# A change to a kernel

A Trainium2 kernel in raw Bass. Each change is traced through the code before it is run; then its result is given, and at the end why.

## The inputs

From the reference program:

~~~python
D_MODEL = 1024
BATCH = 1
SEQ = 256
DEPTH = 2
MEM_LEN = 256
RMS_EPS = 1e-6
ROPE_THETA = 500000.0
ROPE_FRACTION = 4
Q_BLOCK = 128
MOBA_HEADS = 6
MOBA_DIM = 64
MOBA_BLOCK = 256
MOBA_TOPK = 3
MOBA_Q_BLOCK = 64
DIFF_HEADS = 4
DIFF_QK_DIM = 32
DIFF_V_DIM = 64
SB_HEADS = 6
SB_DIM = 64
XATTN_HEADS = 4
XATTN_DIM = 128
MOBA_W = MOBA_HEADS * MOBA_DIM
DIFF_QK_W = DIFF_HEADS * 2 * DIFF_QK_DIM
DIFF_W = DIFF_HEADS * DIFF_V_DIM
SB_W = SB_HEADS * SB_DIM
D_MIX = MOBA_W + DIFF_W + SB_W
IN_SPLIT_SIZES = (MOBA_W, MOBA_W, MOBA_W, MOBA_W,
                  DIFF_QK_W, DIFF_QK_W, DIFF_W, DIFF_W,
                  SB_W, SB_W, SB_W, SB_W)
D_IN = 4 * MOBA_W + 2 * DIFF_QK_W + 2 * DIFF_W + 4 * SB_W
XATTN_W = XATTN_HEADS * XATTN_DIM
CONV_DIM = 512
CONV_WIDTH = 3
NSA_HEADS = 8
NSA_GROUPS = 2
HEADS_PER_GROUP = NSA_HEADS // NSA_GROUPS
HEAD_DIM = 64
ROT_DIM = HEAD_DIM // 4
CMP_BLOCK = 32
CMP_STRIDE = 16
CMP_HIDDEN = 256
SLC_BLOCK = 64
N_SELECT = 16
WINDOW = 512
def setup_inputs(seed=0):
    out = dict(first_inputs(seed))
    for name, value in second_inputs(seed + 1).items():
        if name != "x":
            out[name + "_2"] = value
    return out
def setup_inputs(seed=0):
    import zlib
    import numpy as np
    out = dict(_drawn_inputs(seed))
    spreads = {}
    factors = {'diff_lambda_q1': 5.779,
     'diff_head_norm_g': 3.618,
     'xattn_norm_g': 8.0,
     'mem_norm_g': 6.189,
     'mem_norm_2': 7.115,
     'cmp_pos_k_2': 58.595,
     'cmp_k_b1_2': 64.0,
     'cmp_v_b1_2': 64.0,
     'cmp_pos_v_2': 8.0,
     'cmp_k_w1_2': 3.673,
     'cmp_k_w2_2': 3.346}
    for name, (base, spread) in spreads.items():
        noise = np.random.default_rng([zlib.crc32(name.encode()), seed]).standard_normal(out[name].shape)
        drawn = base * np.exp(spread * noise) if base else spread * noise
        out[name] = __import__('jax').numpy.asarray(drawn.astype(out[name].dtype))
    for name, factor in factors.items():
        out[name] = (out[name] * factor).astype(out[name].dtype)
    return out
~~~

## The kernel

This version passes the check below. Parts that the changes do not touch are left out, as marked.

~~~python
import math
from contextlib import ExitStack
import numpy as np
import concourse.bass as bass
from concourse import mybir
F32 = mybir.dt.float32
BF16 = mybir.dt.bfloat16
F32R = mybir.dt.float32r
I32 = mybir.dt.int32
ALU = mybir.AluOpType
ACT = mybir.ActivationFunctionType
AX = mybir.AxisListType
P = 128
SEQ = 256
T = SEQ // P
D = 1024
KC = D // P
DEPTH = 2
# ... lines 19 to 23 left out
HD = 64
# ... lines 25 to 27 left out
D_FF = 2816
FC = D_FF // P
# ... lines 30 to 32 left out
CMP_L, CMP_STRIDE, CMP_HID = 32, 16, 256
NCMP = SEQ // CMP_STRIDE - 1
NPAD = NCMP + 1
# ... lines 36 to 40 left out
NB = 512
def cols_units(name, chunks, first=0):
# ... lines 43 to 82 left out
class Job:
    def __init__(self, bank, full, drained):
        self.bank = bank
# ... lines 86 to 96 stand in the diff
    def take_bank(self, b, full=None):
        self.uses[b] += 1
# ... lines 99 to 105 stand in the diff
def program(nc, ctx, A):
    def sb(name, shape, dt=F32):
# ... lines 108 to 110 left out
    bank = [ctx.enter_context(nc.psum_tensor(f"bank{i}", [P, NB], F32)) for i in range(8)]
# ... lines 112 to 115 left out
    rows = sb("rows", [P, T, D])
    attn = sb("attn", [P, T, D])
# ... lines 118 to 120 left out
    hT, memS, fS = (h_hi, h_lo), (m_hi, m_lo), (f_hi, f_lo)
# ... lines 122 to 131 left out
    sumsq4 = sb("sumsq4", [P, T, T])
    ms = sb("ms", [P, T])
    rstd = sb("rstd", [P, T])
# ... lines 135 to 139 left out
    def part(n):
# ... lines 141 to 168 left out
    gain_row = part(D)
# ... lines 170 to 214 left out
    full = [sem(f"bank{i}_full") for i in range(8)]
    drained = [sem(f"bank{i}_drained") for i in range(8)]
# ... lines 217 to 221 left out
    mem_hi = sem("memory_hi_ready")
    x_loaded = [sem(f"x_loaded{t}") for t in range(T)]
    mem_loaded, params_loaded, row_loaded, stored = map(
# ... lines 225 to 227 left out
    x_ready = sem("x_ready")
    sumsq_ready = sem("sumsq_ready")
# ... lines 230 to 232 left out
    memT_ready = sem("memT_ready")
# ... lines 234 to 251 left out
    ysum_part, ysum_done = sem("nsa_part_ready"), sem("nsa_part_added")
    bsum_part, bsum_done = sem("branch_part_ready"), sem("branch_part_added")
    u_ready = sem("conv_u_ready")
# ... lines 255 to 260 stand in the diff
    width_of = [u[2] * u[4] for _, u in plan_of]
    nth_split = np.cumsum([0 if x else 1 for x in is_raw]).tolist()
# ... lines 263 to 266 left out
    def release(n, event=None):
# ... lines 268 to 273 left out
    def plan_turn(n):
        jobs = take(n)
        for j in jobs:
            turns_hi[0] += 1
            j.hi = turns_hi[0]
        return jobs
# ... lines 280 to 282 left out
        jobs = take(n)
# ... lines 284 to 288 left out
        jobs = take(T)
# ... lines 290 to 293 left out
    def plan_attention(groups):
        n = sum(groups)
        S, PT, O, first = [], [], [], {}
# ... lines 297 to 309 left out
        jobs = dict(btw=btw, O=[], pv=pvs[0])
# ... lines 311 to 315 left out
        last = (ffn_out_used, outs[0] + FC)
        acc = [B.take_bank(b, last if b == 3 else None) for b in range(4)]
        inner, out_unit = [], []
# ... lines 319 to 330 left out
        B.at = 3
        return dict(acc=acc, inner=inner, base=base, out_unit=out_unit)
    def plan_layer1(l):
        J = {}
# ... lines 335 to 362 left out
    def plan_layer2(l):
        J = L2[l]
        if l == 0:
# ... lines 366 to 371 stand in the diff
        J["hT"] = plan_norm()
        J["q"] = plan_block(4)
# ... lines 374 to 386 left out
        J["cpT"] = take(1)
        J["conv"] += plan_cols(1)
# ... lines 389 to 405 stand in the diff
    mem1 = L1[0]["mem1"]
    mem2 = take(4)
    L2 = [{} for _ in range(DEPTH)]
    for l in range(DEPTH):
        plan_layer2(l)
    n_units = len(units)
    assert n_units == len(plan_of) == A["stream"].shape[0], (n_units, len(plan_of))
# ... lines 413 to 434 stand in the diff
    order += ["mem2"]
    for l in range(DEPTH):
        order += [("m", l, 0), ("m", l, 2), ("mixed", l), ("m", l, 4)]
    rows_at = {key: T * i for i, key in enumerate(order)}
# ... lines 439 to 447 left out
    small = [
# ... lines 449 to 474 left out
    def nsa_heads():
        out = []
        for chunk, slot in ((8, 3), (9, 5)):
            for h in range(NSA_H):
                g, j = h // HPG, h % HPG
                v0 = (2 * slot + g) * HD
                out.append(dict(q=qkT[64 * g:64 * g + 64, 4 + j, :], k=qkT[64 * g:64 * g + 64, chunk, :],
                                v=kv[:, :, v0:v0 + HD]))
# ... lines 483 to 488 stand in the diff
    PI_F = float(np.nextafter(np.float32(math.pi), np.float32(0)))
    def raw_drain(eng, job, v):
        wait_full(eng, job)
        tokens = bank[job.bank][0:HD, :].rearrange("p (g n two) -> p g n two", g=NSA_G, two=2)
        for odd in range(2):
            dst = cmp_raw[HD * odd:HD * odd + HD, 2 * v:2 * v + 2, :]
            if v == 0:
                ins = eng.activation(dst, tokens[:, :, :, odd], ACT.Copy)
            else:
                ins = eng.tensor_copy(dst, tokens[:, :, :, odd])
        ins.then_inc(drained[job.bank], 1)
    block = ctx.enter_context(nc.Block())
    @block.sync
# ... lines 502 to 511 stand in the diff
            sp.dma_start(raw[:, u % RAW, :], A["stream"][u]).then_inc(loaded[u % RAW], 16)
        for t in range(T):
            sp.wait_ge(x_ready, x_at(DEPTH - 1, 2) + t + 1)
            sp.dma_start(A["out"][t * P:(t + 1) * P, :], x[:, t, :]).then_inc(stored, 16)
        sp.wait_ge(stored, 16 * T)
    @block.tensor
    def _(pe):
# ... lines 519 to 528 left out
        def mark(mm, u):
            if units[u][0] is weights_used:
                mm.then_inc(weights_used, 1)
        def product(out, stat, mov, first, last):
# ... lines 533 to 539 stand in the diff
                    if c == 0:
                        wait_empty(pe, job)
# ... lines 542 to 547 stand in the diff
                    mark(mm, u)
                mm.then_inc(job.full[0], 1)
        def project_rows(jobs, src, nk, per_unit, width, turned_by=None):
            for step in range(nk // per_unit):
                u, w = next_unit()
                for t, job in enumerate(jobs):
                    if step == 0:
                        wait_empty(pe, job)
                    for kk in range(per_unit):
                        k = step * per_unit + kk
                        if turned_by and t == 0 and k % 2 == 0:
                            wait_drained(pe, turned_by[k // 2])
                        mm = product(bank[job.bank][:, 0:width], [part[:, k, t * P:(t + 1) * P] for part in src],
                                     [part[:, kk * width:(kk + 1) * width] for part in w], k == 0, k == nk - 1)
                    if k == nk - 1:
                        mm.then_inc(job.full[0], 1)
                mark(mm, u)
        def turn(jobs, src):
            for i, job in enumerate(jobs):
                wait_empty(pe, job)
                for c in range(2):
                    for t in range(T):
                        mm = pe.transpose(bank[job.bank][:, c * SEQ + t * P:c * SEQ + (t + 1) * P],
                                          src(2 * i + c, t), ident[:, :])
                mm.then_inc(job.full[0], 1)
        def turn_rows(jobs, key):
            for t in range(T):
                pe.wait_ge(rows_ready, rows_at[key] + t + 1)
                for i, job in enumerate(jobs):
                    if t == 0:
                        wait_empty(pe, job)
                    for c in range(2):
                        mm = pe.transpose(bank[job.bank][:, c * SEQ + t * P:c * SEQ + (t + 1) * P],
# ... lines 581 to 595 left out
        def attention(J, heads, causal_heads):
            n = J["n"]
            for i in range(n + 3):
                if i < n:
# ... lines 600 to 609 left out
                    else:
                        for t in range(T):
                            mm = pe.matmul(out[:, t * SEQ:(t + 1) * SEQ], h["q"][:, t * P:(t + 1) * P],
                                           h["k"], start=True, stop=True)
                    mm.then_inc(job.full[0], 1)
                if 2 <= i < n + 2:
# ... lines 616 to 622 left out
                    if causal_heads:
                        mm = pe.transpose(out[:, SEQ:SEQ + P], p[:, SEQ + P:2 * SEQ], ident[:, :])
                    else:
                        pe.transpose(out[:, SEQ:SEQ + P], p[:, P:SEQ], ident[:, :])
                        mm = pe.transpose(out[:, SEQ + P:2 * SEQ], p[:, SEQ + P:2 * SEQ], ident[:, :])
                    mm.then_inc(job.full[0], 1)
                if i >= 3:
                    i3 = i - 3
                    g = max(k for k, s in enumerate(J["starts"]) if s <= i3)
                    first = i3 == J["starts"][g]
# ... lines 633 to 637 left out
                    weighted_sum(bank[job.bank][:, c0:c0 + 2 * v.shape[2]], probsT[:, i3 % 3, :], v,
                                 first, causal_heads).then_inc(pv_done, 1)
        def swiglu(J, turned_by):
            for pair in range(FC // 2 + 1):
                if pair < FC // 2:
                    project_cols(J["inner"][2 * pair:2 * pair + 2], hT, None if pair else turned_by)
                if not pair:
                    continue
# ... lines 646 to 660 stand in the diff
            if l == 0:
# ... lines 662 to 672 stand in the diff
            project_rows(J["qk"][0:2], hT, KC, 2, NB)
            project_rows(J["qk"][2:4], hT, KC, 2, NB)
            project_rows(J["qk"][4:6], hT, KC, 4, 256)
            wait_drained(pe, *J["s"])
            for h in range(SB_H):
# ... lines 678 to 681 left out
                pe.matmul(bank[job.bank][:, SEQ:384], k[:, P:SEQ], q[:, P:SEQ], start=True,
                          stop=True).then_inc(job.full[0], 1)
# ... lines 684 to 689 left out
            for h in range(SB_H):
# ... lines 691 to 697 left out
                pe.matmul(out[:, SEQ:384], later[:, :], l1m[:, h, SEQ:384], start=False, stop=True,
                          skip_group_check=True).then_inc(job.full[0], 1)
# ... lines 700 to 718 left out
            wait_drained(pe, *J["xk"])
# ... lines 720 to 722 left out
            wait_drained(pe, *J["xatt"]["O"])
            turn(J["xoT"], lambda c, t: attn[:, t, c * P:(c + 1) * P])
            project_rows(J["xo"][0:2], hT, 4, 2, NB, J["xoT"])
            project_rows(J["xo"][2:4], hT, 4, 2, NB)
# ... lines 727 to 734 stand in the diff
                project_rows(J["mv"][0:2], memS, KC, 4, 256)
            project_rows(J["mv"][2:4], memS, KC, 4, 256)
            turn_rows(J["hT"], ("m", l, 2))
            project_rows(J["q"], hT, KC, 2, NB, J["hT"])
# ... lines 739 to 741 left out
            for v, job in enumerate(J["crT"]):
                wait_empty(pe, job)
                for g in range(NSA_G):
                    for t in range(T):
                        mm = pe.transpose(bank[job.bank][0:HD, g * SEQ + t * P:g * SEQ + (t + 1) * P],
                                          kv[:, t, v * P + g * HD:v * P + (g + 1) * HD], ident[:, :])
                mm.then_inc(job.full[0], 1)
# ... lines 749 to 752 left out
            for v in range(2):
                for step in range(4):
                    u, w = next_unit()
                    for mm_ in range(4):
                        m = 4 * step + mm_
                        mm = pe.matmul(bank[job.bank][0:2 * NCMP, v * CMP_HID:(v + 1) * CMP_HID],
# ... lines 759 to 766 left out
            for a in range(4):
                mm = pe.transpose(bank[job.bank][:, 2 * NCMP * a:2 * NCMP * (a + 1)],
# ... lines 769 to 792 left out
            for g, job in enumerate(J["cs"]):
                wait_empty(pe, job)
                for t in range(T):
                    for j in range(HPG):
                        c0 = (t * HPG + j) * NPAD
                        mm = pe.matmul(bank[job.bank][:, c0:c0 + NPAD],
                                       qkT[64 * g:64 * g + 64, j, t * P:(t + 1) * P],
                                       kcT[64 * g:64 * g + 64, :], start=True, stop=True)
                mm.then_inc(job.full[0], 1)
# ... lines 802 to 805 left out
            for t in range(T):
                mm = pe.transpose(bank[job.bank][:, t * P:(t + 1) * P],
                                  cs[:, t * NSA_H:(t + 1) * NSA_H, :].rearrange("p h n -> p (h n)"), ident[:, :])
            mm.then_inc(job.full[0], 1)
            project_cols(J["conv"][5:6], hT)
            wait_drained(pe, job)
            for t, job in enumerate(J["co"]):
                wait_empty(pe, job)
                pe.matmul(bank[job.bank][:, :], cmp_pT[:, t, :], vbd[:, :, :].rearrange("p h d -> p (h d)"),
                          start=True, stop=True).then_inc(job.full[0], 1)
            wait_drained(pe, *J["qkT"])
            attention(J["att"], nsa_heads(), True)
            wait_drained(pe, *J["mk"])
# ... lines 819 to 828 stand in the diff
                for b in range(3):
# ... lines 830 to 842 stand in the diff
                project_rows(L2[l + 1]["mv"][0:2], memS, KC, 4, 256)
# ... lines 844 to 851 left out
    def _(pool):
# ... lines 853 to 857 left out
        def select(t, pattern, base, mult, fill, op=ALU.is_ge):
# ... lines 859 to 976 left out
    def _(act):
# ... lines 978 to 988 left out
        def keep_up(last, ahead=2):
            while next_split[0] <= min(last + ahead, n_units - 1):
                u = next_split[0]
                next_split[0] += 1
                if is_raw[u]:
                    continue
                act.wait_ge(loaded[u % RAW], 16 * (u // RAW + 1))
                if split_free(u):
                    act.wait_ge(*split_free(u))
                slot, n = (nth_split[u] - 1) % SPLIT, width_of[u]
                act.activation(w_hi[:, slot, 0:n], raw[:, u % RAW, 0:n], ACT.Copy).then_inc(weights_hi, 1)
        def square_sums(src, wait_rows=None):
            for t in range(T):
                if wait_rows:
                    wait_rows(t)
                act.activation(rows[:, t, :], src[:, t, :], ACT.Square,
                               accum_out=sumsq[:, t:t + 1]).then_inc(sumsq_ready, 1)
        def copied(jobs, dst, factors):
            for i, job in enumerate(jobs):
                if i % 2 == 0:
                    b = bank[job.bank]
                    drain(job, [(dst[:, 2 * i + c, :], b[:, c * SEQ:(c + 1) * SEQ], factors(2 * i + c))
                                for c in range(2)])
        def turned(jobs, dst, factor):
            for i, job in enumerate(jobs):
                wait_full(act, job)
                if isinstance(factor, float):
                    ins = act.activation(dst[0][:, 2 * i:2 * i + 2, :], bank[job.bank][:, :], ACT.Copy, scale=factor)
                else:
                    for c in range(2):
                        ins = act.activation(dst[0][:, 2 * i + c, :], bank[job.bank][:, c * SEQ:(c + 1) * SEQ],
# ... lines 1020 to 1031 stand in the diff
            for i, job in enumerate(J["S"]):
                act.wait_ge(max_ready, base + i + 1)
# ... lines 1034 to 1036 left out
                for t in range(T):
                    n = P if causal_heads and t == 0 else SEQ
                    ins = act.activation(probs[:, i % 3, t * SEQ:t * SEQ + n], b[:, t * SEQ:t * SEQ + n],
# ... lines 1040 to 1050 stand in the diff
                if j >= 2 and j % 2 == 0:
                    keep_up(J["out_unit"][j - 3] if j > 2 else job.last - 2)
                keep_up(job.last)
                wait_full(act, job)
                if j >= 2:
# ... lines 1056 to 1062 stand in the diff
            if l == 0:
                keep_up(-1, 3)
                act.wait_ge(params_loaded, N_SMALL)
            else:
                keep_up(J["xk"][0].last)
                drain(J["xk"][0], [(xkT[:, 0:2, :], bank[J["xk"][0].bank][:, :], 1.0)])
# ... lines 1069 to 1073 left out
            else:
                keep_up(J["xk"][1].last)
                drain(J["xk"][1], [(xkT[:, 2:4, :], bank[J["xk"][1].bank][:, :], 1.0)])
# ... lines 1077 to 1154 left out
        def after_x(l, i):
            return lambda t: act.wait_ge(x_ready, x_at(l, i) - T + t + 1)
# ... lines 1157 to 1165 left out
        def layer2(l):
# ... lines 1167 to 1170 left out
            if l == 0:
                memory_keys(J["mk"])
            else:
# ... lines 1174 to 1180 stand in the diff
                memory_values(J["mv"][0:2], 0)
            memory_values(J["mv"][2:4], 1)
            turned(J["hT"], hT, gained(4, l))
# ... lines 1184 to 1205 left out
            act.activation(cmp_rows[0:2 * NCMP, :], bank[job.bank][0:2 * NCMP, :], ACT.Copy).then_inc(
                drained[job.bank], 1)
# ... lines 1208 to 1213 left out
            ins.then_inc(drained[job.bank], 1)
# ... lines 1215 to 1229 left out
            drain(J["cpT"][0], [(cmp_pT[:, :, :], bank[J["cpT"][0].bank][:, 0:SEQ], 1.0)])
            keep_up(J["conv"][5].last, 3)
# ... lines 1232 to 1239 stand in the diff
                    wait_full(act, job)
                    if n >= 2:
                        wait_drained(act, J["br"][2 * n - 4 + t])
                    act.activation(merge[:, n % 2, t, :], bank[job.bank][:, :], ACT.Tanh,
                                   scale=0.5).then_inc(drained[job.bank], 1)
                keep_up(J["br"][2 * n].last)
            wait_full(act, J["br"][-1])
            keep_up(J["br"][-1].last, 3)
            turned(J["mT"], hT, 0.5)
# ... lines 1249 to 1264 stand in the diff
        memory_hi(mem2, 5, 0, L1[DEPTH - 1]["xv"][-1])
        square_sums(x, lambda t: wait_x1(act, DEPTH, 0, t))
# ... lines 1267 to 1269 left out
    def _(ve):
# ... lines 1271 to 1279 left out
        def drain(job, pieces):
# ... lines 1281 to 1283 left out
            ins.then_inc(drained[job.bank], 1)
        next_split = [0]
        def keep_up(last, ahead=2):
            while next_split[0] <= min(last + ahead, n_units - 1):
                u = next_split[0]
                next_split[0] += 1
                if is_raw[u]:
                    continue
                slot, n = (nth_split[u] - 1) % SPLIT, width_of[u]
                ve.wait_ge(weights_hi, nth_split[u])
                ve.tensor_tensor(w_lo[:, slot, 0:n], raw[:, u % RAW, 0:n], w_hi[:, slot, 0:n].bitcast(F32),
                                 ALU.subtract).then_inc(weights_split, 1)
        def copied(jobs, dst, factors):
            for i, job in enumerate(jobs):
                if i % 2 == 1:
                    b = bank[job.bank]
                    drain(job, [(dst[:, 2 * i + c, :], b[:, c * SEQ:(c + 1) * SEQ], factors(2 * i + c))
                                for c in range(2)])
        def turned(jobs, dst, factor):
            for i, job in enumerate(jobs):
                ve.wait_ge(turn_hi, job.hi)
                if isinstance(factor, float):
                    hi, lo = (part[:, 2 * i:2 * i + 2, :].rearrange("p c n -> p (c n)") for part in dst)
                    ins = ve.scalar_tensor_tensor(out=lo, in0=bank[job.bank][:, :], scalar=factor,
                                                  in1=hi.bitcast(F32), op0=ALU.mult, op1=ALU.subtract)
                else:
                    for c in range(2):
                        ins = ve.scalar_tensor_tensor(
                            out=dst[1][:, 2 * i + c, :], in0=bank[job.bank][:, c * SEQ:(c + 1) * SEQ],
                            scalar=factor(2 * i + c), in1=dst[0][:, 2 * i + c, :].bitcast(F32), op0=ALU.mult,
# ... lines 1314 to 1325 stand in the diff
            ve.wait_ge(sumsq_ready, sq[n] - T + t + 1)
            ve.tensor_scalar(ms[:, t:t + 1], sumsq[:, t:t + 1], 1.0 / D, EPS, ALU.mult, ALU.add).then_inc(ms_ready, 1)
            ve.wait_ge(rstd_ready, T * n + t + 1)
        def normalise(n, src):
            for t in range(T):
# ... lines 1331 to 1351 stand in the diff
                keep_up(job.last)
                wait_full(ve, job)
                ve.tensor_tensor(xs, bank[job.bank][:, :], xs, ALU.add).then_inc(drained[job.bank], 1)
        def attention(J, causal_heads, put, aside=None):
            n = J["n"]
            for i in range(n + 3):
                if i < n:
                    wait_full(ve, J["S"][i])
                    ve.tensor_reduce(negmax[:, i, :], bank[J["S"][i].bank][:, :].rearrange("p (t n) -> p t n", t=T),
                                     AX.X, ALU.max, negate=True).then_inc(max_ready, 1)
# ... lines 1362 to 1369 left out
                for g, s0 in enumerate(J["starts"]):
                    s1 = s0 + J["groups"][g]
                    if i - 3 == s1 - 1:
                        wait_full(ve, J["O"][g])
# ... lines 1374 to 1379 left out
        def put_plain(c_of):
            def put(g, s0, s1, job):
                n = s1 - s0
                c0, dst, width = c_of(g)
# ... lines 1384 to 1418 left out
        def tables():
# ... lines 1420 to 1436 left out
            ve.tensor_reduce(lam_dot[:, :, :], lam_prod[:, :, :, :], AX.X, ALU.add).then_inc(lam_ready, 1)
        def hidden(J, base):
            for j in range(FC):
# ... lines 1440 to 1448 left out
                link(ve.scalar_tensor_tensor(out=h, in0=th, scalar=1.0, in1=b[:, 0:SEQ], op0=ALU.add,
                                             op1=ALU.mult))
                link(ve.scalar_tensor_tensor(out=h, in0=h, scalar=0.5, in1=b[:, SEQ:2 * SEQ],
                                             op0=ALU.mult, op1=ALU.mult))
# ... lines 1453 to 1459 stand in the diff
            if l == 0:
                keep_up(-1, 3)
                ve.wait_ge(params_loaded, N_SMALL)
# ... lines 1463 to 1560 left out
        def layer2(l):
            J = L2[l]
            normalise(norm2(l, 0), x)
            if l == 0:
                for job in J["mk"]:
                    keep_up(job.last)
                keep_up(J["mk"][1].last, 3)
            else:
# ... lines 1569 to 1575 stand in the diff
                memory_values(J["mv"][0:2], 0)
            memory_values(J["mv"][2:4], 1)
            turned(J["hT"], hT, gained(4, l))
# ... lines 1579 to 1589 left out
            def conv_product(c):
# ... lines 1591 to 1593 left out
                ve.tensor_tensor(convT[:, c, 2:SEQ + 2], bank[job.bank][:, SEQ:2 * SEQ], utmp[:, c % 2, :],
                                 ALU.mult).then_inc(drained[job.bank], 1)
# ... lines 1596 to 1644 left out
            def conv_step(i):
                if i == 0:
                    wait_drained(ve, *J["conv"])
                if i < 12:
                    w, c = divmod(i, 4)
                    src, f = convT[:, c, w:w + SEQ], conv_w[:, l, w, c:c + 1]
# ... lines 1651 to 1665 left out
            for t, job in enumerate(J["co"]):
                wait_full(ve, job)
                ve.tensor_tensor(attn[:, t, 0:NSA_W].rearrange("p (h d) -> p h d", h=NSA_H),
                                 bank[job.bank][:, :].rearrange("p (h d) -> p h d", h=NSA_H),
                                 gate_of(0)[:, t].unsqueeze(2).broadcast_to([P, NSA_H, HD]),
                                 ALU.mult).then_inc(drained[job.bank], 1)
            wait_drained(ve, *J["co"])
            def put_nsa(g, s0, s1, job):
# ... lines 1674 to 1676 left out
                ve.tensor_tensor(by_head(rows[:, :, g * 4 * HD:(g + 1) * 4 * HD], 4, HD),
                                 bank[job.bank][:, :].rearrange("p (h t d) -> p h t d", h=4, t=T),
                                 over_dims(gsc[:, s0:s1, :], 4, HD), ALU.mult).then_inc(drained[job.bank], 1)
                wait_drained(ve, job)
# ... lines 1681 to 1687 stand in the diff
                    keep_up(J["merge"][2 * n].last)
                    for t in range(T):
                        job = J["br"][2 * n + t]
# ... lines 1691 to 1694 left out
                        dst = rows[:, t, cols] if b == 0 else attn[:, t, 0:NB]
                        ve.scalar_tensor_tensor(out=dst, in0=merge[:, n % 2, t, :], scalar=1.0,
                                                in1=bank[job.bank][:, :], op0=ALU.add,
                                                op1=ALU.mult).then_inc(drained[job.bank], 1)
                        if b:
                            wait_drained(ve, job)
                            ins = ve.tensor_tensor(rows[:, t, cols], rows[:, t, cols], dst, ALU.add)
                            if n == 5:
# ... lines 1703 to 1722 stand in the diff
        memory_lo(DEPTH + 1, 5, 0)
        ve.wait_ge(row_loaded, 16)
        for t in range(T):
            mean(final, t)
            ve.scalar_tensor_tensor(out=x[:, t, :], in0=x[:, t, :], scalar=rstd[:, t:t + 1], in1=gain_row,
                                    op0=ALU.mult, op1=ALU.mult).then_inc(x_ready, 1)
# ... lines 1729 to 1768 left out
        w, order = table[name]
# ... lines 1770 to 1819 left out
~~~

## The check

Each version is built for the chip and then run in the instruction-level simulator with its race detector on. The run must end, and the outputs must be finite and agree with the reference within bounds. A version can fail by a data race, a semaphore race, a deadlock, NaN or inf, wrong values, a read of memory that it has not written, or a refusal by the build. The simulator fills memory that was never written with NaN and refuses most reads of bytes that still belong to an earlier tile.

## Change 1, to the kernel above

~~~diff
--- before.py
+++ after.py
@@ -86,11 +86,13 @@
         self.full = full
         self.drained = drained
         self.last = None
+        self.also = None
         self.hi = None
 class Banks:
     def __init__(self, full, drained):
         self.full_sem, self.drained_sem = full, drained
         self.fulls, self.uses, self.at = [0] * 8, [0] * 8, 0
+        self.also = {}
     def take(self, among=8, base=0, full=None):
         self.at += 1
         return self.take_bank(base + self.at % among, full)
@@ -99,7 +101,12 @@
         if full is None:
             self.fulls[b] += 1
             full = (self.full_sem[b], self.fulls[b])
-        return Job(b, full, self.uses[b])
+        job = Job(b, full, self.uses[b])
+        job.also = self.also.pop(b, None)
+        return job
+    def read_twice(self, jobs, event):
+        for job in jobs:
+            self.also[job.bank] = event
 def build(nc, args):
     with ExitStack() as ctx:
         program(nc, ctx, args)
@@ -255,6 +262,17 @@
     conv_split = sem("conv_branch_split")
     nsag_ready = sem("nsa_gate_tanh_ready")
     dsum_ready, dpow_ready = sem("diff_ms_ready"), sem("diff_rstd_ready")
+    mem1_norm = 1
+    def norm1(l, i):
+        return 0 if (l, i) == (0, 0) else 1 + 2 * l + i
+    mem2_norm = 1 + 2 * DEPTH
+    final = mem2_norm + 1
+    def norm2(l, i):
+        return final + 1 + 6 * l + i
+    sq = []
+    for n in range(norm2(DEPTH, 0)):
+        post = n > final and (n - final - 1) % 2 == 1
+        sq.append((sq[-1] if sq else 0) + (2 * T if post else T))
     B = Banks(full, drained)
     plan_of = all_units()
     is_raw = [u[0].startswith("cmp_") for _, u in plan_of]
@@ -366,6 +384,7 @@
             J["mk"] = plan_cols(2)
         J["hT1"] = plan_norm()
         J["ffn1"] = plan_ffn()
+        B.read_twice(J["ffn1"]["acc"], (sumsq_ready, sq[norm2(l, 1)]))
         if l == 0:
             J["mv"] = plan_block(2)
         J["mv"] += plan_block(2)
@@ -389,17 +408,20 @@
         J["co"] = take(2)
         J["att"] = plan_attention([4, 4, 4, 4])
         J["matt"] = plan_attention([2, 2])
-        J["yT"] = plan_turn(4)
         J["merge"], J["br"] = [], []
-        for _ in range(6):
+        for n in range(6):
             J["merge"] += plan_block(4)
             J["br"] += plan_block(2)
+            if n == 0:
+                J["yT"] = plan_turn(4)
         J["mT"] = plan_turn(4)
         J["out"] = plan_block(4) + plan_block(4)
+        B.read_twice(J["out"], (sumsq_ready, sq[norm2(l, 3)]))
         if l + 1 < DEPTH:
             L2[l + 1]["mk"] = plan_cols(2)
         J["hT2"] = plan_norm()
         J["ffn2"] = plan_ffn()
+        B.read_twice(J["ffn2"]["acc"], (sumsq_ready, sq[norm2(l, 5)]))
         if l + 1 < DEPTH:
             L2[l + 1]["mv"] = plan_block(2)
     L1 = [plan_layer1(l) for l in range(DEPTH)]
@@ -413,22 +435,13 @@
     def wait_empty(pe, job):
         if job.drained > 1:
             pe.wait_ge(drained[job.bank], job.drained - 1)
+        if job.also:
+            pe.wait_ge(*job.also)
     def wait_full(eng, job):
         eng.wait_ge(*job.full)
     def wait_drained(eng, *jobs):
         for job in jobs:
             eng.wait_ge(drained[job.bank], job.drained)
-    mem1_norm = 1
-    def norm1(l, i):
-        return 0 if (l, i) == (0, 0) else 1 + 2 * l + i
-    mem2_norm = 1 + 2 * DEPTH
-    final = mem2_norm + 1
-    def norm2(l, i):
-        return final + 1 + 6 * l + i
-    sq = []
-    for n in range(norm2(DEPTH, 0)):
-        post = n > final and (n - final - 1) % 2 == 1
-        sq.append((sq[-1] if sq else 0) + (2 * T if post else T))
     order = [("n", 0, 0), "mem1", ("merged", 0), ("n", 0, 1)]
     for l in range(1, DEPTH):
         order += [("n", l, 0), ("merged", l), ("n", l, 1)]
@@ -483,6 +496,8 @@
         return out
     def memory_heads(xqT):
         return [dict(q=xqT[:, h, :], k=xkT[:, h, :], v=xv[:, :, XD * h:XD * h + XD]) for h in range(X_H)]
+    BY_TILE = [(0, 0), (1, 0), (0, 1), (1, 1)]
+    BY_COLUMNS = [(0, 0), (0, 1), (1, 0), (1, 1)]
     CONSTS = 21
     TWO_PI = (6.28125, float(np.float32(2 * math.pi - 6.28125)),
               2 * math.pi - 6.28125 - float(np.float32(2 * math.pi - 6.28125)))
@@ -502,10 +517,10 @@
     def _(sp):
         for t in range(T):
             sp.dma_start(x[:, t, :], A["x"][t * P:(t + 1) * P, :]).then_inc(x_loaded[t], 16)
+        for dst, src in small:
+            sp.dma_start(dst, src).then_inc(params_loaded, 16)
         for u in range(n_units):
             if u == 2:
-                for dst, src in small:
-                    sp.dma_start(dst, src).then_inc(params_loaded, 16)
                 sp.dma_start(attn[:, :, :], A["mem"].rearrange("(t p) n -> p t n", p=P)).then_inc(mem_loaded, 16)
             if u >= RAW:
                 sp.wait_ge(*raw_free(u - RAW))
@@ -533,7 +548,9 @@
             pe.matmul(out, stat[0], mov[0], start=first, stop=False)
             pe.matmul(out, stat[0], mov[1], start=False, stop=False)
             return pe.matmul(out, stat[1], mov[0], start=False, stop=last)
-        def project_cols(jobs, src, turned_by=None):
+        def memory_chunk(n, k):
+            pe.wait_ge(memT_ready, (n - 1) * KC // 2 + k // 2 + 1)
+        def project_cols(jobs, src, turned_by=None, memory=None):
             for job in jobs:
                 for c in range(2):
                     u, w = next_unit()
@@ -542,6 +559,8 @@
                     for k in range(KC):
                         if turned_by and k % 2 == 0:
                             wait_drained(pe, turned_by[k // 2])
+                        if memory and k % 2 == 0:
+                            memory_chunk(memory, k)
                         mm = product(bank[job.bank][:, c * SEQ:(c + 1) * SEQ],
                                      [part[:, k * P:(k + 1) * P] for part in w],
                                      [part[:, k, :] for part in src], k == 0, k == KC - 1)
@@ -646,15 +665,16 @@
                 for j in (2 * pair - 2, 2 * pair - 1):
                     u, w = next_unit()
                     wait_drained(pe, J["inner"][j])
-                    for c in range(2):
-                        for t in range(T):
-                            job = J["acc"][2 * c + t]
-                            if j == 0:
-                                wait_empty(pe, job)
-                            mm = product(bank[job.bank][:, :], [part[:, j % 4, t * P:(t + 1) * P] for part in fS],
-                                         [part[:, c * NB:(c + 1) * NB] for part in w], j == 0, j == FC - 1)
-                            if j == FC - 1 and (c, t) != (1, 1):
-                                mm.then_inc(job.full[0], 1)
+                    tiles = [(c, t) for t in range(T) for c in range(2)] if j == FC - 1 else [
+                        (c, t) for c in range(2) for t in range(T)]
+                    for c, t in tiles:
+                        job = J["acc"][2 * c + t]
+                        if j == 0:
+                            wait_empty(pe, job)
+                        mm = product(bank[job.bank][:, :], [part[:, j % 4, t * P:(t + 1) * P] for part in fS],
+                                     [part[:, c * NB:(c + 1) * NB] for part in w], j == 0, j == FC - 1)
+                        if j == FC - 1 and (c, t) != (1, 1):
+                            mm.then_inc(job.full[0], 1)
                     mm.then_inc(ffn_out_used, 1)
         def layer1(l):
             J = L1[l]
@@ -662,11 +682,9 @@
                 turn_rows(J["hT"], ("n", l, 0))
                 project_cols(J["s"], hT, J["hT"])
                 turn_rows(mem1, "mem1")
-                pe.wait_ge(memT_ready, l + 1)
-                project_cols(J["xk"], memS)
+                project_cols(J["xk"], memS, memory=l + 1)
             else:
-                pe.wait_ge(memT_ready, l + 1)
-                project_cols(J["xk"][0:1], memS)
+                project_cols(J["xk"][0:1], memS, memory=l + 1)
                 turn_rows(J["hT"], ("n", l, 0))
                 project_cols(J["xk"][1:2], memS)
                 project_cols(J["s"], hT, J["hT"])
@@ -727,8 +745,7 @@
         def layer2(l):
             J = L2[l]
             if l == 0:
-                pe.wait_ge(memT_ready, DEPTH + l + 1)
-                project_cols(J["mk"], memS)
+                project_cols(J["mk"], memS, memory=DEPTH + l + 1)
             turn_rows(J["hT1"], ("m", l, 0))
             swiglu(J["ffn1"], J["hT1"])
             if l == 0:
@@ -819,10 +836,6 @@
             wait_drained(pe, *J["mv"])
             wait_drained(pe, *J["qmem"])
             attention(J["matt"], memory_heads(xqT2), False)
-            pe.wait_ge(ysum_done, 4 * (l + 1))
-            wait_drained(pe, *J["matt"]["O"])
-            turn(J["yT"], lambda c, t: attn[:, t, c * P:(c + 1) * P])
-            wait_drained(pe, *J["yT"])
             wait_drained(pe, *J["conv"])
             pe.wait_ge(conv_split, l + 1)
             for c in range(2):
@@ -830,13 +843,17 @@
                     n = 2 * (3 * c + b)
                     project_rows(J["merge"][n:n + 2], hT, KC, 2, NB)
                     src = fS if b == 0 else [part[:, 4 * b - 4:4 * b, :] for part in memS]
-                    project_rows(J["br"][n:n + 2], src, 4, 2, NB)
+                    project_rows(J["br"][n:n + 2], src, 4, 2, NB,
+                                 J["yT"][2 * b - 2:2 * b] if b and not c else None)
+                    if n == 0:
+                        pe.wait_ge(ysum_done, 4 * (l + 1))
+                        wait_drained(pe, *J["matt"]["O"])
+                        turn(J["yT"], lambda c, t: attn[:, t, c * P:(c + 1) * P])
             turn_rows(J["mT"], ("mixed", l))
             project_rows(J["out"][0:2], hT, KC, 2, NB, J["mT"])
             project_rows(J["out"][2:4], hT, KC, 2, NB)
             if l + 1 < DEPTH:
-                pe.wait_ge(memT_ready, DEPTH + l + 2)
-                project_cols(L2[l + 1]["mk"], memS)
+                project_cols(L2[l + 1]["mk"], memS, memory=DEPTH + l + 2)
             turn_rows(J["hT2"], ("m", l, 4))
             swiglu(J["ffn2"], J["hT2"])
             if l + 1 < DEPTH:
@@ -1020,12 +1037,13 @@
                                              ACT.Copy, scale=factor(2 * i + c))
                 ins.then_inc(turn_hi, 1)
         def memory_hi(mem_jobs, which, l, last_read):
-            wait_drained(act, *mem_jobs)
             if last_read is not None:
                 wait_full(act, last_read)
             for c in range(KC):
+                wait_drained(act, mem_jobs[c // 2])
                 ins = act.activation(m_hi[:, c, :], memnT[:, c, :], ACT.Copy, scale=gain_cols[:, which, l, c:c + 1])
-            ins.then_inc(mem_hi, 1)
+                if c % 2 == 1:
+                    ins.then_inc(mem_hi, 1)
         def gained(which, l):
             return lambda c: gain_cols[:, which, l, c:c + 1]
         def softmax_numerators(J, causal_heads, base):
@@ -1040,11 +1058,12 @@
                                          ACT.Exp, bias=negmax[:, i, t:t + 1],
                                          accum_out=rowsum[:, i, t:t + 1])
                 ins.then_inc(drained[job.bank], 1)
-        def post_squares(jobs):
-            for j, job in enumerate(jobs):
+        def post_squares(jobs, which):
+            for c, t in which:
+                job = jobs[2 * c + t]
                 wait_full(act, job)
-                act.activation(rows[:, j % 2, (j // 2) * NB:(j // 2 + 1) * NB], bank[job.bank][:, :], ACT.Square,
-                               accum_out=sumsq4[:, j % 2, j // 2:j // 2 + 1]).then_inc(sumsq_ready, 1)
+                act.activation(attn[:, t, c * NB:(c + 1) * NB], bank[job.bank][:, :], ACT.Square,
+                               accum_out=sumsq4[:, t, c:c + 1]).then_inc(sumsq_ready, 1)
         def tanh_gates(J, base):
             for j in range(FC):
                 job = J["inner"][j]
@@ -1056,7 +1075,7 @@
                     wait_drained(act, J["inner"][j - 2])
                 act.activation(ffn_th[:, j % 2, 0:SEQ], bank[job.bank][:, 0:SEQ], ACT.Tanh,
                                scale=0.5).then_inc(ffn_th_ready, 1)
-            keep_up(J["out_unit"][-1], 3)
+            keep_up(J["out_unit"][-1])
         def layer1(l):
             J = L1[l]
             square_sums(x, lambda t: wait_x1(act, l, 0, t))
@@ -1174,7 +1193,7 @@
                 memory_values(J["mv"][0:2], 0)
             turned(J["hT1"], hT, gained(3, l))
             tanh_gates(J["ffn1"], 2 * FC * l)
-            post_squares(J["ffn1"]["acc"])
+            post_squares(J["ffn1"]["acc"], BY_TILE)
             keep_up(J["ffn1"]["out_unit"][-1], 4)
             square_sums(x, after_x(l, 1))
             if l == 0:
@@ -1232,8 +1251,9 @@
             drain(J["conv"][5], [(bT[:, 2 * SEQ:4 * SEQ], bank[J["conv"][5].bank][:, :], 1.0)])
             softmax_numerators(J["att"], True, 18 * DEPTH + 20 * l)
             softmax_numerators(J["matt"], False, 18 * DEPTH + 20 * l + 16)
-            turned(J["yT"], memS, 1.0)
             for n in range(6):
+                if n == 1:
+                    turned(J["yT"], memS, 1.0)
                 for t in range(T):
                     job = J["merge"][2 * n + t]
                     keep_up(job.last)
@@ -1249,16 +1269,18 @@
             keep_up(J["out"][0].last)
             if l + 1 < DEPTH:
                 memory_hi(mem2, 5, l + 1, J["br"][-1])
-            wait_full(act, J["out"][1])
+            keep_up(J["out"][0].last, 3)
+            post_squares(J["out"], BY_COLUMNS[0:2])
             keep_up(J["out"][2].last)
-            post_squares(J["out"])
+            post_squares(J["out"], BY_COLUMNS[2:4])
             keep_up(J["out"][2].last, 4 if l + 1 < DEPTH else 3)
             square_sums(x, after_x(l, 2))
             if l + 1 < DEPTH:
                 memory_keys(L2[l + 1]["mk"])
             turned(J["hT2"], hT, gained(6, l))
             tanh_gates(J["ffn2"], 2 * FC * l + FC)
-            post_squares(J["ffn2"]["acc"])
+            post_squares(J["ffn2"]["acc"], BY_TILE)
+            keep_up(J["ffn2"]["out_unit"][-1], 3)
         for l in range(DEPTH):
             layer1(l)
         copied(mem2, memnT, lambda c: 1.0)
@@ -1314,12 +1336,13 @@
                             op1=ALU.subtract)
                 ins.then_inc(drained[job.bank], 1)
         def memory_lo(n, which, l):
-            ve.wait_ge(mem_hi, n)
             for c in range(KC):
+                ve.wait_ge(mem_hi, (n - 1) * KC // 2 + c // 2 + 1)
                 ins = ve.scalar_tensor_tensor(out=m_lo[:, c, :], in0=memnT[:, c, :],
                                               scalar=gain_cols[:, which, l, c:c + 1],
                                               in1=m_hi[:, c, :].bitcast(F32), op0=ALU.mult, op1=ALU.subtract)
-            ins.then_inc(memT_ready, 1)
+                if c % 2 == 1:
+                    ins.then_inc(memT_ready, 1)
         def gained(which, l):
             return lambda c: gain_cols[:, which, l, c:c + 1]
         def mean(n, t):
@@ -1331,21 +1354,27 @@
                 mean(n, t)
                 ve.tensor_scalar(rows[:, t, :], src[:, t, :], rstd[:, t:t + 1], None,
                                  ALU.mult).then_inc(rows_ready, 1)
-        def post_norm(n, jobs, factor, row):
-            ve.wait_ge(row_loaded, 16 * row)
+        def times_gain(jobs, which):
+            for c, t in which:
+                job = jobs[2 * c + t]
+                wait_full(ve, job)
+                ve.tensor_tensor(rows[:, t, c * NB:(c + 1) * NB], bank[job.bank][:, :],
+                                 gain_row[:, c * NB:(c + 1) * NB], ALU.mult).then_inc(drained[job.bank], 1)
+        def post_norm(n, jobs, factor, order):
+            done = 2 if order is BY_COLUMNS else 0
+            first = 3 if order is BY_COLUMNS else 2
+            times_gain(jobs, order[done:first])
             for t in range(T):
-                ve.wait_ge(sumsq_ready, sq[n] - T + t + 1)
+                ve.wait_ge(sumsq_ready, sq[n] - 2 * T + (first if t == 0 else 2 * T))
                 link(ve.tensor_tensor(ms[:, t:t + 1], sumsq4[:, t, 0:1], sumsq4[:, t, 1:2], ALU.add))
                 ve.tensor_scalar(ms[:, t:t + 1], ms[:, t:t + 1], 1.0 / (D * factor * factor),
                                  EPS / (factor * factor), ALU.mult, ALU.add).then_inc(ms_ready, 1)
+                if t == 0:
+                    times_gain(jobs, order[first:])
                 ve.wait_ge(rstd_ready, T * n + t + 1)
-                for c in range(2):
-                    job = jobs[2 * c + t]
-                    ve.scalar_tensor_tensor(out=rows[:, t, c * NB:(c + 1) * NB], in0=bank[job.bank][:, :],
-                                            scalar=rstd[:, t:t + 1], in1=gain_row[:, c * NB:(c + 1) * NB],
-                                            op0=ALU.mult, op1=ALU.mult).then_inc(drained[job.bank], 1)
                 wait_drained(ve, jobs[t], jobs[2 + t])
-                ve.tensor_tensor(x[:, t, :], x[:, t, :], rows[:, t, :], ALU.add).then_inc(x_ready, 1)
+                ve.scalar_tensor_tensor(out=x[:, t, :], in0=rows[:, t, :], scalar=rstd[:, t:t + 1], in1=x[:, t, :],
+                                        op0=ALU.mult, op1=ALU.add).then_inc(x_ready, 1)
         def add_to_x(jobs, c=0):
             for j, job in enumerate(jobs):
                 xs = x[:, j % 2, (j // 2 + c) * NB:(j // 2 + c + 1) * NB]
@@ -1453,7 +1482,7 @@
                 link(ve.tensor_copy(f_hi[:, j % 4, :], h))
                 ve.tensor_tensor(f_lo[:, j % 4, :], h, f_hi[:, j % 4, :].bitcast(F32),
                                  ALU.subtract).then_inc(drained[job.bank], 1)
-            keep_up(J["out_unit"][-1], 3)
+            keep_up(J["out_unit"][-1])
         def layer1(l):
             J = L1[l]
             normalise(norm1(l, 0), x)
@@ -1569,7 +1598,8 @@
                 memory_values(J["mv"][0:2], 0)
             turned(J["hT1"], hT, gained(3, l))
             hidden(J["ffn1"], 2 * FC * l)
-            post_norm(norm2(l, 1), J["ffn1"]["acc"], 0.5, 3 * l + 2)
+            ve.wait_ge(row_loaded, 16 * (3 * l + 2))
+            post_norm(norm2(l, 1), J["ffn1"]["acc"], 0.5, BY_TILE)
             keep_up(J["ffn1"]["out_unit"][-1], 4)
             normalise(norm2(l, 2), x)
             if l == 0:
@@ -1681,7 +1711,6 @@
                 ve.engine_nop().then_inc(ysum_part, 1)
             attention(J["att"], True, put_nsa, conv_step)
             attention(J["matt"], False, put_plain(lambda g: (NSA_W + 2 * XD * g, attn, XD)))
-            turned(J["yT"], memS, 1.0)
             for c in range(2):
                 for b in range(3):
                     n = 3 * c + b
@@ -1703,20 +1732,30 @@
                                 ins.then_inc(rows_ready, 1)
                             else:
                                 link(ins)
+                    if n == 0:
+                        turned(J["yT"], memS, 1.0)
             keep_up(J["br"][-1].last, 3)
             turned(J["mT"], hT, 0.5)
             keep_up(J["out"][0].last)
             if l + 1 < DEPTH:
                 memory_lo(DEPTH + l + 2, 5, l + 1)
-            keep_up(J["out"][2].last, 3)
-            post_norm(norm2(l, 3), J["out"], 1.0, 3 * l + 3)
-            keep_up(J["out"][2].last, 4 if l + 1 < DEPTH else 3)
+            keep_up(J["out"][0].last, 3)
+            ve.wait_ge(row_loaded, 16 * (3 * l + 3))
+            times_gain(J["out"], BY_COLUMNS[0:2])
+            keep_up(J["out"][2].last)
+            post_norm(norm2(l, 3), J["out"], 1.0, BY_COLUMNS)
+            if l + 1 < DEPTH:
+                keep_up(J["out"][2].last, 4)
             normalise(norm2(l, 4), x)
             if l + 1 < DEPTH:
                 keep_up(L2[l + 1]["mk"][1].last, 3)
+            else:
+                keep_up(J["out"][2].last, 3)
             turned(J["hT2"], hT, gained(6, l))
             hidden(J["ffn2"], 2 * FC * l + FC)
-            post_norm(norm2(l, 5), J["ffn2"]["acc"], 0.5, 3 * l + 4)
+            ve.wait_ge(row_loaded, 16 * (3 * l + 4))
+            post_norm(norm2(l, 5), J["ffn2"]["acc"], 0.5, BY_TILE)
+            keep_up(J["ffn2"]["out_unit"][-1], 3)
         for l in range(DEPTH):
             layer1(l)
         copied(mem2, memnT, lambda c: 1.0)
~~~

### Trace

1. Diff inventory.
- `Job.also`, `Banks.also` and `read_twice` give the next job of a bank an extra wait; `sq` and the norm indices move up.
- Three `read_twice` calls cover `ffn1.acc`, `out` and `ffn2.acc`.
- `yT` is planned and run after merge/br 0.
- `small` DMAs come ahead of the weight-unit DMAs, right after the x loads.
- `mem_hi` and `memT_ready` count four per norm.
- The last SwiGLU unit runs tile by tile.
- `post_squares` writes junk to `attn` instead of `rows`.
- `post_norm` multiplies by the gain before rstd is known, through `times_gain`.
- Several `keep_up` distances change.

2. Memory counts. `memory_hi` increments at c=1,3,5,7, so four per norm. For n=1 `memory_lo` waits `(n-1)*KC//2 + c//2 + 1`: 1,1,2,2,3,3,4,4; for n=3 it waits 9 to 12. PE's `memory_chunk(n,k)` uses the same numbers at k=0,2,4,6. The k=6 wait covers everything, so the later `xk[1:2]` and `mv` need none. ACT waits `mem_jobs[c // 2]` drained before reading each chunk; VE's read follows `mem_hi`, so it inherits that wait. The old last-reader wait is kept ahead of the loop. This closes.

3. Square counts. A post norm owns 2T=4 increments. BY_TILE runs (0,0),(1,0),(0,1),(1,1): t=0 waits `sq-4+2`, after both its columns; t=1 waits `sq`. BY_COLUMNS runs (0,0),(0,1),(1,0),(1,1): t=0 waits `sq-4+3`, where (1,0) is third; t=1 waits `sq`. ACT's two calls `[0:2]` and `[2:4]` keep that order.

4. `times_gain` coverage. BY_TILE does `order[0:2]`, then `order[2:]`. BY_COLUMNS does `[0:2]` outside, `[2:3]`, then `[3:]`. Each job is drained once. The x update waits `jobs[t], jobs[2 + t]` drained, which closes VE's read-after-write on `rows`. `gain_row` is guarded by `row_loaded`, now placed before the first multiply. Algebra: `bank*gain*rstd + x` is the old value with another rounding order.

5. SwiGLU full events. At j=FC-1 the tiles run (0,0),(1,0),(0,1),(1,1). The first three increment their bank's full; the last product is still (1,1), and `mm.then_inc(ffn_out_used, 1)` matches the planned event of bank 3.

6. Does PE overwrite an acc bank while ACT still squares it? VE may now drain first. `read_twice(acc, (sumsq_ready, sq[norm2(l, 1)]))` puts a wait for all four squares on the next job, executed in `wait_empty`. After ffn1 `B.at = 3`: the four l=0 mv jobs take banks 4 to 7, and hT takes 0 to 3 and carries the event. For `out`, jobs at x+1..x+4 are followed by mk and hT2, and each bank's next job pops its event. The squares do not depend on PE work after those jobs, so no cycle forms.

7. Can ACT and VE read one bank together? Both wait only `wait_full`, so ACT's Square and VE's gain multiply can overlap on all 128 partitions. The Trainium skill's PSUM page says two engines reading the same bank and quadrant collide in hardware, reads included. Neither access writes the bank, so there is no unordered data change for an access-order detector; whether this simulator also reports read against read is not shown. This stays a risk.

8. Junk in `attn`. For ffn1, earlier PE transposes of `attn` precede the acc products in PE order, and ACT waits full. For `out`, VE's last use of `attn` is the n=5 sum carrying `rows_ready`, which `turn_rows(mT)` waits before `out` is computed. Later VE writes of `attn` come after VE's `sumsq_ready` waits. VE writes `rows` in `times_gain` after acc or out full, hence after PE's row transposes; ACT's next `square_sums` into `rows[t]` waits `x_ready`, after VE read `rows[t]`. This closes.

9. Moved `yT`. PE: merge0, br0, `ysum_done`, yT, merge1, br1. ACT calls `turned(yT)` at n=1 start, VE after n=0; the plan numbers it between br0 and mT, so `turn_hi` agrees. br for b=1 waits `yT[0:2]` at k=0,2; b=2 waits `yT[2:4]`; c=1 follows in order. VE's n=1 write of `attn[:, t, 0:NB]` needs br1 full, which follows the transposes on PE. `memS` is rewritten only after yT full, later than PE's mk and mv reads.

10. `rows` at n=0. `put_nsa` fills `rows` for a sum counted by `ysum_done`; VE's n=0 then writes `rows[:, t, cols]`, the c=0 half. Formerly br0 came after PE's `ysum_done` wait; now it does not. What orders VE's write after the parts g=0,1 in columns 0:512 are read? Merge0 still follows `conv_split`, and the parts come from group ends i=6 and 10. Which engine increments `conv_split`, the summing code, and the waits before VE's n=0 write are left out, so neither a missing edge nor a closing one can be shown. For n=1 onward the `ysum_done` wait precedes br1, which covers the rest.

11. Split streams. VE's `keep_up(merge[2n].last)` reaches two units further, the two br units, before it waits br full. In `out`, both engines keep up to out[0].last+3, wait the first block, then reach out[2].last+2, all four units of block two included. ACT's +4 needs a raw slot behind VE's +2, and VE's work there needs only squares already issued. After ffn2 both now run +3 after the post norm; the two following mv units are inside the earlier +2. No cycle appears. The small DMAs only move earlier, with the same total.

12. Weighing. No certain deadlock, miscount or wrong value appears. The riskiest new access is the paired ACT and VE read of an accumulator bank; its reuse is closed by `pe.wait_ge(*job.also)`, while the simultaneous read itself rests on the checker. The second risk is the n=0 write of `rows`, whose ordering lines are left out. The forecast is a pass with notable risk of a race report.

Verdict before the run: it passes the check (chance of passing: 60 in 100).

### Result

The version failed with a data race.

~~~text
PsumBankConflict: PSUM bank conflict (core 0): DVE READ(bank0) and the earlier Activation READ(bank0) both use PSUM bank 0, partitions 0-31, and nothing orders them: the earlier instruction is Activation instruction #466 and engine DVE is only synchronized with Activation instructions through #465.
Prior Instruction I-15247 : ACT Activation wait:S[bank0_full]>=25 out=[dt.float32@attn_set:[[2048, 128], [1, 512]], dt.float32@sumsq4_set:[[4, 128], [1, 1]]] in=[dt.float32@bank0_set:[[512, 128], [1, 512]], 0, 1, 0] func=ActivationFunctionType.Square  update:S[sumsq_ready]++1
Current Instruction I-18250 : DVE TensorTensor wait:S[bank0_full]>=25 out=[dt.float32@rows_set:[[2048, 128], [1, 512]]] in=[dt.float32@bank0_set:[[512, 128], [1, 512]], dt.float32@work_set+9976:[[11520, 128], [1, 512]]] op=AluOpType.mult  update:S[bank0_drained]++1
~~~

## Trying a fix

Step 7 found it: Activation's Square I-15247 and DVE's multiply I-18250 each wait only for bank0_full>=25, so both read bank 0 unordered. DVE must first wait for that tile's sumsq_ready count. Putting this in times_gain covers all three post norms, both tile orders.

~~~diff
--- before.py
+++ after.py
@@ -1355,8 +1355,10 @@
                 ve.tensor_scalar(rows[:, t, :], src[:, t, :], rstd[:, t:t + 1], None,
                                  ALU.mult).then_inc(rows_ready, 1)
-        def times_gain(jobs, which):
-            for c, t in which:
+        def times_gain(n, jobs, order, first, last):
+            for i in range(first, last):
+                c, t = order[i]
                 job = jobs[2 * c + t]
                 wait_full(ve, job)
+                ve.wait_ge(sumsq_ready, sq[n] - 2 * T + i + 1)
                 ve.tensor_tensor(rows[:, t, c * NB:(c + 1) * NB], bank[job.bank][:, :],
                                  gain_row[:, c * NB:(c + 1) * NB], ALU.mult).then_inc(drained[job.bank], 1)
@@ -1364,5 +1366,5 @@
             done = 2 if order is BY_COLUMNS else 0
             first = 3 if order is BY_COLUMNS else 2
-            times_gain(jobs, order[done:first])
+            times_gain(n, jobs, order, done, first)
             for t in range(T):
                 ve.wait_ge(sumsq_ready, sq[n] - 2 * T + (first if t == 0 else 2 * T))
@@ -1371,5 +1373,5 @@
                                  EPS / (factor * factor), ALU.mult, ALU.add).then_inc(ms_ready, 1)
                 if t == 0:
-                    times_gain(jobs, order[first:])
+                    times_gain(n, jobs, order, first, 2 * T)
                 ve.wait_ge(rstd_ready, T * n + t + 1)
                 wait_drained(ve, jobs[t], jobs[2 + t])
@@ -1742,5 +1744,5 @@
             keep_up(J["out"][0].last, 3)
             ve.wait_ge(row_loaded, 16 * (3 * l + 3))
-            times_gain(J["out"], BY_COLUMNS[0:2])
+            times_gain(norm2(l, 3), J["out"], BY_COLUMNS, 0, 2)
             keep_up(J["out"][2].last)
             post_norm(norm2(l, 3), J["out"], 1.0, BY_COLUMNS)
~~~

Tile i of a post norm waits for sq[n] - 4 + i + 1, the increment of its own Square, so each bank is read by Activation first and DVE second. Activation's squares wait for no later DVE work, so no cycle appears. A pass is favoured; the main risk is a hidden second race, at the n=0 write of rows after the moved ysum_done wait. Chance of passing: 72 in 100.

The patched version failed with a data race.

~~~text
RaceCondition: Single-core race (core 0)
WRITE(rows) without proper synchronization with prior op READ(rows) which is Pool instruction #148, but this WRITE is only synchronized with Pool instructions through #147.
Prior Instruction I-14014 :  PL TensorTensor wait:S[nsa_part_ready]>=1 out=[dt.float32@attn_set:[[2048, 128], [1024, 2], [1, 256]]] in=[dt.float32@attn_set:[[2048, 128], [1024, 2], [1, 256]], dt.float32@rows_set:[[2048, 128], [1024, 2], [1, 256]]] op=AluOpType.add  update:S[nsa_part_added]++1
[cut]
~~~

### A second try, on top of the first

The first fault is gone; a second one it hid now shows, the one step 10 left open. Pool's I-14014, instruction #148, waits nsa_part_ready>=1 and reads rows in 256-wide pieces. A later write of rows, cut from the message, is ordered only through #147. It is likely DVE's n=0 write of rows[:, t, cols]. Formerly br0's full event followed PE's ysum_done wait; the change moved that wait behind br0, so full no longer implies that Pool has read its parts. DVE has to wait for Pool itself. ysum_done >= 4 * (l + 1), the count PE still uses before yT, covers all four parts. Placing it after n=0's keep_up leaves merge0, br0 and the moved yT as the change arranged them; later n are covered through br1.

~~~diff
--- before.py
+++ after.py
@@ -1718,4 +1718,6 @@
                     n = 3 * c + b
                     keep_up(J["merge"][2 * n].last)
+                    if n == 0:
+                        ve.wait_ge(ysum_done, 4 * (l + 1))
                     for t in range(T):
                         job = J["br"][2 * n + t]
~~~

DVE's n=0 write now follows all four Pool additions of its layer, so the read of rows in #148 is ordered before it. Pool's additions formerly finished before merge0 began, so they need nothing that DVE does after this wait, and the weight splits for merge0 and br0 precede it. No cycle appears. The remaining risk is a third fault in left-out lines, such as another access of rows; a pass is favoured. Chance of passing: 78 in 100.

The patched version passed the check.

The pass confirms both waits together, in simulation, not on a chip; both faults are cured. DVE gives up reading a bank while Activation still reads it, and starting n=0's writes before all four additions. `put_nsa` puts only parts 0 and 1 in columns 0:512, so waiting for all four orders more than that write needs. The writer in the second message is cut and the lines that set `cols` are left out; that it was DVE's n=0 write is inferred, and the pass with this one wait added bears it out. "DVE must first wait" is too strong: Activation could wait for the drain. So is "has to wait for Pool itself": PE's wait ahead of br0 would serve. The `also` waits are now redundant.

## Why change 1 failed

The first rule comes from the message and the Trainium skill's PSUM page: two engines in one bank and quadrant at the same time collide, reads against reads included, and colliding readers mostly get wrong data. Formerly `ve.wait_ge(sumsq_ready, sq[n] - T + t + 1)` stood before the bank read: for t=0 three of the four squares, covering both of its banks, for t=1 all four. A chip would be harmed whenever the reads overlap (not run).

The second rule: a write of `rows` needs an edge from every earlier reader of those bytes, and a full event says nothing of Pool beyond what PE waited for before it.

The trace in hindsight. Step 7 went wrong in its weighing. It had the pair, "ACT's Square and VE's gain multiply can overlap", and the bank rule. It then argued that an access-order detector would see no unordered data change, and step 12 let that outweigh the rule. The run reports such a pair as a data race. The removed `sumsq_ready` wait before the bank read showed what had kept the engines apart.

Step 6 is right that `also` guards against PE's next write, but that wait is on PE and orders nothing between ACT and VE. Step 12's "closed by `pe.wait_ge(*job.also)`" covers reuse only, as that step itself says.

Step 10's doubt about VE writing `rows` at n=0 was well placed: the second run reported a race on `rows` against a Pool read, and the patched version, which adds a `ysum_done` wait there, passes. Step 12 ranked it second; it showed only once the first fault was gone. The counts in steps 2 to 5 hold on recount.

To carry over. When a change lets a second engine read a PSUM bank as soon as the matmul's full event arrives, look for a wait ordering it against the other engine's access to that bank and quadrant, read or write. Read against read counts as a conflict, and a wait on PE before reuse does not supply that order. When a change moves a wait on PE behind a product, check what that product's full event used to imply for other engines.
